# A change to a kernel

A Trainium2 kernel in raw Bass. Each change is traced through the code before it is run; then its result is given, and at the end why.

## The inputs

From the reference program:

~~~python
D_MODEL = 1024
BATCH = 1
SEQ = 256
DEPTH = 1
POOL_WINDOWS = (2, 4, 8, 16)
POOL_GROUPS = len(POOL_WINDOWS)
POOL_WIDTH = D_MODEL // 2
POOL_GROUP_DIM = POOL_WIDTH // POOL_GROUPS
ATTN_HEADS = 8
HEAD_DIM = 64
ATTN_WIDTH = ATTN_HEADS * HEAD_DIM
MOBA_BLOCK = 256
MOBA_TOPK = 3
MOBA_Q_CHUNK = 64
ROPE_THETA = 500000.0
ROT_DIM = HEAD_DIM // 4
N_BRANCHES = 2
IN_PROJ_WIDTH = POOL_WIDTH + 3 * ATTN_WIDTH + N_BRANCHES * D_MODEL
PEER_HEADS = 8
PEER_NKEYS = 128
PEER_EXPERTS = PEER_NKEYS * PEER_NKEYS
PEER_QDIM = 256
PEER_HALF = PEER_QDIM // 2
PEER_TOPK = 16
PEER_TOKEN_CHUNK = 128
EPS = 1e-6
NEG = -1e30
CHUNK = 64
N_HEADS_A = 8
N_HEADS_B = 8
D_A = N_HEADS_A * HEAD_DIM
D_B = N_HEADS_B * HEAD_DIM
D_MIX = D_A + D_B
N_LEFT_CHUNKS = 8
BAND_CHUNKS = N_LEFT_CHUNKS + 1
REL_CLIP = 128
Q_BLOCK = 128
D_FF = 2816
CONV_WIDTH = 3
LN_EPS = 1e-5
DEEPNORM_ALPHA = (2.0 * DEPTH) ** 0.25
DEEPNORM_BETA = (8.0 * DEPTH) ** -0.25
PROJ_COLS = 3 * D_A + N_HEADS_A + 3 * D_B
def setup_inputs(seed=0):
    out = dict(first_inputs(seed))
    for name, value in second_inputs(seed + 1).items():
        if name != "x":
            out[name + "_2"] = value
    return out
def setup_inputs(seed=0):
    import zlib
    import numpy as np
    out = dict(_drawn_inputs(seed))
    spreads = {}
    factors = {'b_ada': 4.549,
     'norm_mix_g': 8.0,
     'pool_scale': 3.049,
     'norm_ffn_g': 18.483,
     'norm_final_g': 2.731,
     'b_forget_2': 37.784,
     'rel_bias_2': 3.541,
     'ln1_b_2': 2.828,
     'conv_b_2': 6.493,
     'ln2_b_2': 2.839}
    for name, (base, spread) in spreads.items():
        noise = np.random.default_rng([zlib.crc32(name.encode()), seed]).standard_normal(out[name].shape)
        drawn = base * np.exp(spread * noise) if base else spread * noise
        out[name] = __import__('jax').numpy.asarray(drawn.astype(out[name].dtype))
    for name, factor in factors.items():
        out[name] = (out[name] * factor).astype(out[name].dtype)
    return out
~~~

## The kernel

This version passes the check below. Parts that the changes do not touch are left out, as marked.

~~~python
from collections import deque
from contextlib import ExitStack
import numpy as np
import concourse.bass as bass
from concourse import mybir
F32 = mybir.dt.float32
F32R = mybir.dt.float32r
U32 = mybir.dt.uint32
ALU = mybir.AluOpType
ACT = mybir.ActivationFunctionType
AX = mybir.AxisListType
P = 128
T = 256
# ... lines 14 to 17 left out
NW = 4
# ... lines 19 to 26 left out
CONST = dict(ident=128, ones=128, iota=16, eps=1, eps5=1, one=1, rot=128, cmask=384, cosm=256, sinm=256)
# ... lines 28 to 36 left out
CONST_FIRST = CONST_AT["rot"][0]
# ... lines 38 to 49 left out
CHUNKS, N_FIRST = chunk_table()
USED = ("ada", "in", "br", "out", "keys", "q", "in2", "out2", "up", "down")
QUARTERS = [(kind, i, slot, z) for kind, i, slot, nq in sorted(
    CHUNKS, key=lambda c: (USED.index(c[0]), -1 if c[0:2] == ("in2", 2) else c[1])) for z in range(nq)]
QUARTER = {(kind, i, z): q for q, (kind, i, _, z) in enumerate(QUARTERS)}
SLOT_OF = {(kind, i): slot for kind, i, slot, _ in CHUNKS}
# ... lines 56 to 77 left out
def batch_behind(n):
    return next(i for i, (b0, _) in enumerate(BATCHES) if b0 > n)
# ... lines 80 to 115 left out
class Mark:
    def __init__(self, sem, step=1):
        self.sem, self.step, self.n, self.at, self.settled = sem, step, 0, {}, False
    def put(self, name):
        self.n += self.step
        assert self.at.get(name, self.n) == self.n, name
        assert self.settled == (name in self.at), name
        self.at[name] = self.n
        return self.sem, self.step
    def of(self, name):
        return self.at[name] if self.settled else 1
    def settle(self):
        self.n, self.settled = 0, True
class Engine:
    def __init__(self, e):
        self.e, self.passed = e, {}
    def wait_ge(self, mark, name):
        n = mark.of(name)
        if self.passed.get(mark.sem.name, 0) < n:
            self.passed[mark.sem.name] = n
            self.e.wait_ge(mark.sem, n)
# ... lines 137 to 139 left out
class Banks:
# ... lines 141 to 148 left out
    def give(self, name, mark, event, *more):
        self.free.append((self.where[name], ((mark, event), *more)))
def build(nc, x_in, c_in, consts, bands_in, bmask_in, cols, relb, rows, w_ada, w_in, w_pool, w_br, w_out, w_q, keysT, uv, w_in2, w_f2,
          w_out2, w_up, w_down, out, sums):
    with ExitStack() as ctx:
        def sb(name, shape, dt=F32):
            return ctx.enter_context(nc.sbuf_tensor(name, shape, dt))
        def sem(name):
            return ctx.enter_context(nc.semaphore(name))
# ... lines 158 to 171 left out
        area = sb("area", [P, 6 * 1024])
# ... lines 173 to 187 left out
        def K(name):
            a, b = CONST_AT[name]
            return ct[:, a:b]
# ... lines 191 to 195 left out
        ident, ones = K("ident"), K("ones")
# ... lines 197 to 233 left out
        rope_of = {"q": (qT, yT), "k": (kT, small[:, :].rearrange("p (j t) -> p j t", j=4))}
# ... lines 235 to 242 left out
        row_buf = [bufs[b] for b, _ in ROW_BUFS]
        last_rows = {s: max(n for n, (b, _) in enumerate(ROW_BUFS) if b[0] == s) for s in range(NSLOT)}
# ... lines 245 to 262 left out
        gate1 = area[:, 5 * D:6 * D]
        squared = [area[:, 4 * D:5 * D], area[:, 5 * D:6 * D]]
        HALF = [slice(0, 512), slice(512, 1024)]
        by_rstd = [prob[:, 3, z * P:(z + 1) * P] for z in range(2)]
        def col(n, tt, what):
            c = 48 + 8 * tt + ("first", "sum", "squares", "part", "root", "rstd", "rstd alpha").index(what)
            return mx[:, c:c + 1]
        fz, fe, fl = small[0:8, 0:256], small[0:8, 256:512], small[0:8, 512:768]
        cum, ncum = stat[0:8, 0:256], stat[0:8, 256:512]
        hid_hi, hid_lo = three(util_r, 0, KF), three(area_r, 0, KF)
        vbuf = prob[:, :, :].rearrange("p a n -> p (a n)")[:, 0:1024].rearrange("p (a j t) -> p a j t", a=2, j=2)
        gbuf = probT[:, :, :].rearrange("p a n -> p (a n)")[:, 0:1024].rearrange("p (a j t) -> p a j t", a=2, j=2)
        cw, cb = C("cw"), C("cb")
        loaded = [Mark(sem(f"s_chunk{i}"), 16) for i in range(NW + 4)]
        half_loaded = {n: Mark(sem(f"s_half{n[0]}{n[1]}"), 16) for n in (("ada", 0), ("ada", 2), ("in", 0), ("ada", 1), ("ada", 3), ("in2", 2))}
        once = {n: Mark(sem("s_" + n), 16) for n in ("ct", "ct2", "cl", "x", "c", "bands", "wp", "wf", "rb", "bk", "gf", "g1", "b1", "g2", "b2")}
# ... lines 279 to 291 stand in the diff
        def pair(name):
            return bank(name)[:, :].rearrange("p (j t) -> p j t", j=2)
        def unit(kind, i, z):
            return ("quarter", QUARTER[kind, i, z + 1])
        def quarter_read(q):
            kind, i, _, z = QUARTERS[q]
            if (kind, i) == ("in", 0):
                return ("tokens", 0, 1)
            if (kind, i) in TOKEN_CHUNKS:
                return ("quarter", QUARTER[kind, i, 1]) if z < 2 else ("tokens", i, 1)
            if kind == "out2":
                return ("out2", i, z // 2, 1) if i == 0 else ("mix2", 1, z // 2)
            return ("quarter", q)
        def released(kind, i):
            if kind == "ada":
                return made, ("ada", i, 3)
# ... lines 308 to 310 left out
        def mask_of(att, h):
            if att == 1:
                return K("cmask")
# ... lines 314 to 326 left out
        def sync(e):
            sp = Engine(e)
            def load(n):
                kind, i, slot, _ = CHUNKS[n]
# ... lines 331 to 342 left out
                e.dma_start(slots[slot][:, 0:src.shape[-1]], src).then_inc(*loaded[slot].put((kind, i)))
            e.dma_start(csig[0:1, :], c_in).then_inc(*once["c"].put(0))
            e.dma_start(ct[:, 0:CONST_FIRST], consts[:, 0:CONST_FIRST]).then_inc(*once["ct"].put(0))
            e.dma_start(cl[:, :], cols).then_inc(*once["cl"].put(0))
            e.dma_start(x_sb[:, :, :].rearrange("p k t -> p (k t)"), x_in).then_inc(*once["x"].put(0))
            def load_half(kind, i, z):
                slot = SLOT_OF[kind, i]
                part = slice(2048 * z, 2048 * z + 2048)
                e.dma_start(slots[slot][:, part], sources[kind][i][:, part]).then_inc(
                    *(loaded[slot] if z else half_loaded[kind, i]).put((kind, i)))
# ... lines 353 to 361 left out
            e.dma_start(ct[:, CONST_FIRST:], consts[:, CONST_FIRST:]).then_inc(*once["ct2"].put(0))
            e.dma_start(wf[:, :], w_f2).then_inc(*once["wf"].put(0))
            sp.wait_ge(made, ("crow", 1))
            e.dma_start(wp, w_pool).then_inc(*once["wp"].put(0))
            for n in range(6, N_FIRST):
                if CHUNKS[n][0:2] == ("ada", 6):
                    sp.wait_ge(made, ("x low", 1, 7))
                    sp.wait_ge(done, ("tokens", 0, 1))
                    e.dma_start(bands, bands_in).then_inc(*once["bands"].put(0))
                load(n)
            sp.wait_ge(done, ("h2t", 1, 4))
            e.dma_start(g_fin[0:1, :], rows[0:1, :]).then_inc(*once["gf"].put(0))
# ... lines 374 to 378 left out
            for n in range(N_FIRST + 1, len(CHUNKS)):
                load(n)
                if CHUNKS[n][0:2] == ("in2", 3):
                    e.dma_start(util[:, 0:3072], relb).then_inc(*once["rb"].put(0))
                    e.dma_start(bmask, bmask_in).then_inc(*once["bk"].put(0))
                if CHUNKS[n][0:2] == ("up", 1):
                    sp.wait_ge(done, ("heads", 2, 7))
                    for z, name in enumerate(("g1", "b1")):
                        e.dma_start(ln1[z], rows[1 + z:2 + z, :].broadcast_to([P, D])).then_inc(*once[name].put(0))
                if CHUNKS[n][0:2] == ("up", 4):
                    sp.wait_ge(done, ("mix2", 1, 1))
                    for z, name in enumerate(("g2", "b2")):
                        e.dma_start(ln2[z], rows[3 + z:4 + z, :].broadcast_to([P, D])).then_inc(*once[name].put(0))
            for tt in range(2):
                for half in range(2):
                    sp.wait_ge(made, ("row shift", 5, tt, half))
                    e.dma_start(out[tt * P:(tt + 1) * P, HALF[half]], xt[:, tt, HALF[half]]).then_inc(
                        *stored.put((tt, half)))
# ... lines 397 to 402 stand in the diff
                pool.wait_ge(made, ("idx", tt, k // 16))
                if had is not None:
                    pool.wait_ge(done, ("rows", had))
                elif n in LATER_BUFS:
                    h = LATER_BUFS[n][1]
                    pool.wait_ge(done, ("scores", 7, 1) if h == 7 else ("q", h, 1))
                elif b == QUERIES_BUF:
                    pool.wait_ge(done, ("quarter", 39))
                elif b[0] == SLOT_OF["q", 0]:
                    pool.wait_ge(done, ("q", 1, 1) if b[1] else "half of q")
                else:
                    pool.wait_ge(done, {0: ("quarter", 35), 2: ("mix1", 1, 0), 1: ("mix1", 1, 1)}[b[0]])
                e.indirect_dma_start(out=row_buf[n], out_offset=None, in_=uv,
                                     in_offset=bass.IndirectOffsetOnAxis(ap=idx[:, tt, k:k + 1], axis=0)).then_inc(
                    *arrived[n].put(n))
            pool.wait_ge(made, "cum")
            pool.wait_ge(made, ("row gain", 3, 1, 1))
            e.dma_start(sums, cum).then_inc(*spread_sums.put("out"))
            pool.wait_ge(spread_sums, "out")
            e.dma_start(sums_of[:, :, :].rearrange("p k t -> p (k t)"),
                        sums.rearrange("(o h) t -> o (h t)", o=1).broadcast_to([P, 8 * T])).then_inc(*spread_sums.put("in"))
        def scalar(e):
            act = Engine(e)
            def split_high(*qs):
                for q in qs:
                    kind, i, slot, _ = QUARTERS[q]
                    w, _, hi = quarter(q)
                    act.wait_ge(half_loaded[kind, i] if q in (Q2, Q2 + 1) else loaded[slot], (kind, i))
# ... lines 431 to 434 left out
                    e.activation(hi, w, ACT.Copy).then_inc(*high.put(q))
            def copy_unit(name, dst, scale=1.0):
                act.wait_ge(done, name)
                e.activation(dst, pair(name), ACT.Copy, scale=scale).then_inc(*acted.put(name))
# ... lines 439 to 450 left out
            def sqrt_table(where_to):
                e.activation(mx[:, where_to:where_to + 1], K("one"), ACT.Sqrt).then_inc(*acted.put(("root table", where_to)))
            def row_squares(n, tt):
                for half, what in enumerate(("part", "squares")):
                    act.wait_ge(made, ("rows added", n, tt, half))
                    e.activation(junk[n][:, HALF[half]], xt[:, tt, HALF[half]], ACT.Square, accum_out=col(n, tt, what)).then_inc(
                        *acted.put(("row squares", n, tt, half)))
            def row_root(n, tt):
                if n in (2, 3):
                    act.wait_ge(made, ("row part", n, tt))
                act.wait_ge(acted, ("row squares", n, tt, 1))
                act.wait_ge(once["ct"], 0)
                e.activation(col(n, tt, "root"), col(n, tt, "squares"), ACT.Sqrt,
                             bias=col(n, tt, "part") if n in (2, 3) else K("eps" if n == 1 else "eps5"), scale=1.0 / D).then_inc(*acted.put(("root", n, tt)))
# ... lines 465 to 468 left out
            act.wait_ge(once["ct"], 0)
            sqrt_table(43)
            for tt in range(2):
                act.wait_ge(once["x"], 0)
                e.activation(squared[tt], xt[:, tt, :], ACT.Square, accum_out=col(1, tt, "squares")).then_inc(
                    *acted.put(("row squares", 1, tt, 1)))
            for tt in range(2):
                row_root(1, tt)
            def modulated(k):
                act.wait_ge(done, ("turned rows", 1, k // 2))
                act.wait_ge(made, ("aff1", k // 4))
                e.activation(h_sb[:, k, :], pair(("turned rows", k // 2))[:, k % 2, :], ACT.Identity,
                             bias=mod[:, k:k + 1], scale=aff[:, k:k + 1]).then_inc(*acted.put(("modulated", k)))
            def modulated_high(k):
                act.wait_ge(acted, ("modulated", k))
                e.activation(hi_r[:, k, :], h_sb[:, k, :], ACT.Copy).then_inc(*acted.put(("x high", 1, k)))
# ... lines 485 to 497 left out
            for z in (0, 2):
                copy_unit(unit("in", 1, z), qT[:, z:z + 2, :], -0.125)
                split_high(12 + z, 13 + z)
            copy_unit(unit("in", 2, 0), kT[:, 0:2, :])
            split_high(16, 17)
            copy_unit(unit("in", 2, 2), kT[:, 2:4, :])
# ... lines 504 to 508 left out
            copy_unit(unit("in", 4, 0), gates[:, 0:2, :])
            def gate_sigmoid(z):
                act.wait_ge(acted, unit("in", 5 + 2 * z, 2))
                e.activation(gates[:, 8 * z:8 * z + 8, :], gates[:, 8 * z:8 * z + 8, :], ACT.Sigmoid).then_inc(
                    *acted.put(("gate", z)))
            def xy_high(k):
                act.wait_ge(made, ("y", 1, k))
                act.wait_ge(done, ("heads", 1, 7))
                e.activation(A3r[:, 1, k, :], yT[:, k, :], ACT.Copy).then_inc(*acted.put(("xy high", k)))
            for s in range(7):
# ... lines 519 to 523 left out
                if s == 5:
                    for k in range(4):
                        act.wait_ge(acted, ("mix", k))
                        act.wait_ge(done, ("mix", 3))
                        e.activation(A3r[:, 0, k, :], pT[:, k, :], ACT.Copy).then_inc(*acted.put(("xp high", k)))
# ... lines 529 to 533 left out
                copy_unit(unit(kind, c, z), gates[:, 4 * (c - 4) + z:4 * (c - 4) + z + 2, :])
# ... lines 535 to 537 left out
                if 1 <= s <= 4:
                    g = s - 1
                    act.wait_ge(done, ("mix", g))
                    act.wait_ge(once["cl"], 0)
# ... lines 542 to 585 left out
            def forget_high():
                act.wait_ge(once["wf"], 0)
                e.activation(wf_hi, wf[:, :].rearrange("p (k n) -> p k n", k=KD), ACT.Copy).then_inc(
                    *acted.put("wf high"))
# ... lines 590 to 608 left out
            def turned_high(n, dst3, tt, half):
                act.wait_ge(done, ("turned x", n, tt, half))
                e.activation(dst3[:, 4 * half:4 * half + 4, tile[tt]],
                             bank(("turned x", n, tt, half))[:, :].rearrange("p (k t) -> p k t", k=4), ACT.Copy).then_inc(
                    *acted.put(("x high", n, tt, half)))
            for i, (b0, size) in enumerate(BATCHES):
# ... lines 615 to 639 left out
                for (h, z), (copied, _, read) in QUERY_PLAN.items():
# ... lines 641 to 660 left out
            copy_unit(unit("in2", 0, 0), qa[:, 0:2, :], -0.125)
# ... lines 662 to 664 left out
            e.activation(fe, fe, ACT.Ln, bias=K("one")[0:8, :]).then_inc(*acted.put("f log"))
            split_high(Q2 + 10, Q2 + 11)
            copy_unit(unit("in2", 0, 2), qa[:, 2:4, :], -0.125)
            copy_unit(unit("in2", 1, 0), ka[:, 0:2, :])
# ... lines 669 to 673 left out
            def attended_high(k):
                act.wait_ge(done, ("pv", 2, 2 * k + 1))
                act.wait_ge(made, ("x3", 1))
                act.wait_ge(made, ("head mask", k, 1))
                e.activation(y_hi[:, k, :], bank(("out", 2, k))[:, 0:T], ACT.Copy).then_inc(*acted.put(("y high", k)))
            for s in range(10):
# ... lines 680 to 682 left out
                if s in (1, 3):
                    copy_unit(unit(*beside2[s - 1]), qb[:, s - 1:s + 1, :], -0.125)
# ... lines 685 to 691 left out
            def centred_squares(n, tt):
# ... lines 693 to 695 left out
                e.activation(junk[4 + tt], xt[:, tt, :], ACT.Square, bias=col(n, tt, "sum"),
                             accum_out=col(n, tt, "squares")).then_inc(*acted.put(("row squares", n, tt, 1)))
# ... lines 698 to 705 left out
            def hidden_high(i):
                act.wait_ge(made, ("hidden", i))
                act.wait_ge(done, ("pv", 2, 15))
                e.activation(hid_hi[:, 2 * i:2 * i + 2, :], gbuf[:, i % 2], ACT.Copy).then_inc(*acted.put(("hid high", i)))
            def tap(i, z, dst):
                act.wait_ge(done, unit("up", i, z))
                for jj in range(2):
                    f = 2 * i + jj + (KF if z else 0)
                    if i >= 2:
                        act.wait_ge(made, ("hid low", i - 2) if z else ("hidden", i - 2))
                    e.activation(dst[:, jj, :], pair(unit("up", i, z))[:, jj, :], ACT.Identity, bias=cb[:, f:f + 1],
                                 scale=cw[:, 3 * f + 2:3 * f + 3]).then_inc(*acted.put(("tap", i, z, jj)))
# ... lines 718 to 738 left out
            act.wait_ge(made, ("hid low", 10))
# ... lines 740 to 742 left out
        def vector(e):
            dve = Engine(e)
            def split_low(*qs):
                for q in qs:
                    w, lo, hi = quarter(q)
                    dve.wait_ge(high, q)
                    e.tensor_tensor(lo, w, hi.bitcast(F32), ALU.subtract).then_inc(*low.put(q))
            def copy_unit(name, dst):
                dve.wait_ge(done, name)
                e.tensor_copy(dst, pair(name)).then_inc(*made.put(name))
            def ada(c, js=range(4)):
                for j in js:
                    dve.wait_ge(half_loaded["ada", c] if c < 4 and j < 2 else loaded[SLOT_OF["ada", c]], ("ada", c))
                    wv = slots[SLOT_OF["ada", c]][:, j * D:(j + 1) * D]
                    dve.wait_ge(made, ("crow", 1))
                    e.tensor_tensor_reduce(wv, crow, wv, 1.0, 0.0, ALU.mult, ALU.add,
                                           mod[:, 4 * c + j:4 * c + j + 1]).then_inc(*made.put(("ada", c, j)))
            def x_low(n, src3, hi3, k, span=ALL):
                dve.wait_ge(acted, ("x high", n, k))
                e.tensor_tensor(lo_r[:, k, span], src3[:, k, span], hi3[:, k, span].bitcast(F32), ALU.subtract).then_inc(
                    *made.put(("x low", n, k)))
            def four_low(name, ks):
                src3, dst3, hi3 = (pT, A3r[:, 5], A3r[:, 0]) if name == "xp" else (yT, A3r[:, 4], A3r[:, 1])
                for k in ks:
                    dve.wait_ge(acted, (name + " high", k))
                    e.tensor_tensor(dst3[:, k, :], src3[:, k, :], hi3[:, k, :].bitcast(F32), ALU.subtract).then_inc(
                        *made.put((name + " low", k)))
            def rope(name):
# ... lines 771 to 779 stand in the diff
                    dve.wait_ge(made, ("cos", name, j0))
                    e.tensor_tensor(xs, xs, ss, ALU.add).then_inc(*made.put(("roped", name, j0)))
            def normed(att, i):
                p, m = prob[:, i % 4, :], mx[:, 8 * (i % 4):8 * (i % 4) + 8]
                dve.wait_ge(acted, ("exp", att, i, 1))
                e.reciprocal(m[:, 6:8], m[:, 4:6]).then_inc(*made.put(("recip", att, i)))
                dve.wait_ge(made, ("recip", att, i))
                for tt in range(2):
                    e.tensor_scalar(p[:, cols_of[tt]], p[:, cols_of[tt]], m[:, 6 + tt:7 + tt], None, ALU.mult).then_inc(
                        *made.put(("normed", att, i, tt)))
            def masked(att, i):
                p, m = prob[:, i % 4, :], mx[:, 8 * (i % 4):8 * (i % 4) + 8]
                dve.wait_ge(done, ("heads", att, i))
                if i >= 4:
                    dve.wait_ge(done, ("turn", att, i - 4))
                dve.wait_ge(once["ct2"], 0)
# ... lines 796 to 801 left out
            def pool_gated(z):
                dve.wait_ge(done, ("quarter", 32 + z))
                dve.wait_ge(acted, ("gate", 0))
                dve.wait_ge(done, unit("in", 7, 2))
                e.tensor_tensor(merged[:, 2 * z:2 * z + 2, :], pair(("quarter", 32 + z)), gates[:, 2 * z:2 * z + 2, :],
# ... lines 807 to 810 left out
            def attended_low(k):
                dve.wait_ge(acted, ("y high", k))
# ... lines 813 to 829 left out
            def row_part(n, tt):
                dve.wait_ge(acted, ("row squares", n, tt, 0))
                e.tensor_scalar(col(n, tt, "part"), col(n, tt, "part"), 1.0 / D, K("eps"), ALU.mult, ALU.add).then_inc(
# ... lines 833 to 852 left out
            def affine1(kh):
                four = slice(4 * kh, 4 * kh + 4)
                both = mod[:, 0:16].rearrange("p (a k) -> p a k", a=2)[:, :, four]
                dve.wait_ge(once["cl"], 0)
# ... lines 857 to 875 left out
            rope("q")
# ... lines 877 to 881 left out
            rope("k")
# ... lines 883 to 914 left out
            for z in range(4):
# ... lines 916 to 918 left out
                e.tensor_tensor(g, pair(("quarter", 36 + z)), g, ALU.mult).then_inc(*made.put(("gated", 4 + z)))
# ... lines 920 to 942 left out
            def top16(key, n, val, ind, src, scratch):
# ... lines 944 to 950 left out
                for j in range(n):
                    e.match_replace(scratch[:, j, :], val[:, j, 0:8], src[:, j, :], LOWEST).then_inc(
                        *made.put((*key, "rest", j)))
                yield
                for j in range(n):
                    dve.wait_ge(made, (*key, "rest", j))
                    e.max(val[:, j, 8:16], scratch[:, j, :]).then_inc(*made.put((*key, "second", j)))
                yield
                for j in range(n):
                    dve.wait_ge(made, (*key, "second", j))
                    e.max_index(ind[:, j, 8:16], val[:, j, 8:16], scratch[:, j, :]).then_inc(*made.put((*key, "at2", j)))
                yield
            def route(tt, h0, nh, mem):
# ... lines 964 to 972 left out
                for h in range(nh):
                    e.tensor_tensor(cand[:, h, :].rearrange("p (a c) -> p a c", a=16),
                                    sv4[:, h, 0, :].unsqueeze(2).broadcast_to([P, 16, 16]),
                                    sv4[:, h, 1, :].unsqueeze(1).broadcast_to([P, 16, 16]), ALU.add).then_inc(
# ... lines 977 to 989 left out
                for z, pos in ((0, hi), (1, lo)):
                    yield
                    dve.wait_ge(made, (*key, "lo") if z == 0 else (*key, "picked", 0))
                    e.tensor_tensor(hot[:, 0:nh], pos[:, 0:nh, :].unsqueeze(3).broadcast_to(four),
                                    K("iota").unsqueeze(1).unsqueeze(1).broadcast_to(four), ALU.is_equal).then_inc(
                        *made.put((*key, "hot", z)))
                    dve.wait_ge(made, (*key, "hot", z))
                    e.tensor_tensor(hot[:, 0:nh], hot[:, 0:nh], si4[:, 0:nh, z, :].unsqueeze(2).broadcast_to(four),
# ... lines 998 to 1009 left out
                e.tensor_tensor(g3, cv[:, 0:nh, :], cv[:, 0:nh, 0:1].broadcast_to([P, nh, 16]), ALU.subtract).then_inc(
# ... lines 1011 to 1017 left out
                e.tensor_tensor(g3, g3, mx[:, 40:40 + nh].unsqueeze(2).broadcast_to([P, nh, 16]), ALU.mult).then_inc(
                    *made.put(("gw", tt, h0 + nh - 1)))
                yield
            def advance(steps, n):
                for _ in range(n):
                    next(steps, None)
            routing = (step for group in ROUTES for step in route(*group, area[:, 4096:6144]))
# ... lines 1025 to 1037 left out
            def x3_again(tt):
                dve.wait_ge(made, ("row rstd alpha", 3, tt))
                e.tensor_scalar(xt[:, tt, :], xg[3][:, tt, :], col(3, tt, "rstd alpha"), None, ALU.mult).then_inc(
                    *made.put(("x3", tt)))
            def turned_low(n, hi3, lo3, tt, half):
                dve.wait_ge(acted, ("x high", n, tt, half))
                e.tensor_tensor(lo3[:, 4 * half:4 * half + 4, tile[tt]],
                                bank(("turned x", n, tt, half))[:, :].rearrange("p (k t) -> p k t", k=4),
                                hi3[:, 4 * half:4 * half + 4, tile[tt]].bitcast(F32), ALU.subtract).then_inc(
                    *made.put(("x low", n, tt, half)))
            for i, (b0, size) in enumerate(BATCHES):
                tt, k0 = divmod(b0, 128)
                if b0 == 124:
                    dve.wait_ge(acted, "wf high")
                    e.tensor_tensor(wf_lo, wf[:, :].rearrange("p (k n) -> p k n", k=KD), wf_hi.bitcast(F32),
                                    ALU.subtract).then_inc(*made.put("wf low"))
# ... lines 1054 to 1099 left out
            e.tensor_tensor_scan(cum, ones[0:8, 0:1].broadcast_to([8, T]), fl, 0.0, ALU.mult, ALU.add).then_inc(
# ... lines 1101 to 1105 left out
            copy_unit(unit("in2", 1, 2), ka[:, 2:4, :])
            def head_mask(h):
                for tt in range(2):
                    dve.wait_ge(acted, ("own sums", 1))
                    dve.wait_ge(spread_sums, "in")
                    e.scalar_tensor_tensor(mask_of(2, h)[:, cols_of[tt]], sums_of[:, h, 0:P + P * tt],
                                           mx[:, 32 + 8 * tt + h:33 + 8 * tt + h], K("cmask")[:, cols_of[tt]], ALU.add,
# ... lines 1113 to 1115 left out
            for s in range(10):
# ... lines 1117 to 1122 left out
                if s in (2, 4):
                    copy_unit(unit(*beside2[s - 1]), kb[:, s - 2:s, :])
# ... lines 1125 to 1128 left out
                if s in (2, 4):
                    four = slice(2 * s - 4, 2 * s)
                    dve.wait_ge(once["rb"], 0)
                    dve.wait_ge(once["bk"], 0)
                    e.tensor_tensor(bm[:, four, :], bmask.unsqueeze(1).broadcast_to([P, 4, 384]), bm[:, four, :],
# ... lines 1134 to 1177 left out
            dve.wait_ge(once["g1"], 0)
            dve.wait_ge(done, ("pv", 2, 15))
            dve.wait_ge(once["b1"], 0)
            row_sum(4, 0, "mix2", range(2), (made, ("x3", 0)))
            row_mean(4, 0)
            row_centre(4, 0, ln1[0])
            row_sum(4, 1, "mix2", (0,), (made, ("x3", 1)))
# ... lines 1185 to 1194 left out
            def hidden_low(i):
                dve.wait_ge(acted, ("hid high", i))
                e.tensor_tensor(hid_lo[:, 2 * i:2 * i + 2, :], gbuf[:, i % 2], hid_hi[:, 2 * i:2 * i + 2, :].bitcast(F32),
                                ALU.subtract).then_inc(*made.put(("hid low", i)))
            def conv(i, z, dst):
                v = pair(unit("up", i, z))
                for m in (1, 0):
                    sh = 2 - m
                    for jj in range(2):
                        f = 2 * i + jj + (KF if z else 0)
                        dve.wait_ge(acted, ("tap", i, z, 1))
                        if m == 0:
                            dve.wait_ge(made, ("conv1", i, z, jj))
                        e.scalar_tensor_tensor(dst[:, jj, sh:T], v[:, jj, 0:T - sh], cw[:, 3 * f + m:3 * f + m + 1],
                                               dst[:, jj, sh:T], ALU.mult, ALU.add).then_inc(
                            *made.put(("conv1" if m else "conv", i, z, jj)))
# ... lines 1211 to 1231 left out
            dve.wait_ge(once["g2"], 0)
            dve.wait_ge(once["b2"], 0)
            dve.wait_ge(done, unit("up", 10, 2))
# ... lines 1235 to 1239 left out
        def tensor(e):
            pe = Engine(e)
            banks = Banks(where)
            def group(name):
                return ps[banks.take(pe, name)]
            def wait_low(q):
                pe.wait_ge(low, q)
            def passes(q, x):
                _, lo, hi = quarter(q)
                return (hi, x[0]), (hi, x[1]), (lo, x[0])
            def columns(kind, i, z, x, x_ready, freed, emptied=None):
                name = unit(kind, i, z)
                o = group(name)
                for jj in range(2):
                    q = QUARTER[kind, i, z + jj]
                    wait_low(q)
                    for k in range(KD):
                        for event in x_ready(k):
                            pe.wait_ge(made, event)
                        for n, (w, r) in enumerate(passes(q, x)):
                            ins = e.matmul(o[:, jj * T:(jj + 1) * T], w[:, k, :], r[:, k, :], start=(k == 0 and n == 0),
                                           stop=(k == KD - 1 and n == 2))
                    ins.then_inc(*done.put(("quarter", q)))
                banks.give(name, freed, emptied or name)
            def tokens(kind, i, z, x, x_ready, tiles=range(2)):
                if z == 0:
                    for tt in tiles:
                        group(("tokens", i, tt))
# ... lines 1268 to 1273 left out
                wait_low(q)
                wait_low(q + 1)
                for tt in tiles:
                    o = ps[where["tokens", i, tt]][:, z * P:(z + 2) * P].rearrange("p (q n) -> p q n", q=2)
                    for k in range(KD):
                        for event in x_ready(k):
                            pe.wait_ge(made, event)
                        for n, (w, r) in enumerate(((wh, x[0]), (wh, x[1]), (wl, x[0]))):
                            ins = e.matmul(o, r[:, k, tt * P:(tt + 1) * P], w[:, k, :, :], start=(k == 0 and n == 0),
                                           stop=(k == KD - 1 and n == 2))
                    if tt == 0 and z == 0:
                        ins.then_inc(*done.put(("quarter", q)))
                    elif z == 0:
                        ins.then_inc(*done.put(("quarter", q + 1)))
                    else:
                        ins.then_inc(*done.put(("tokens", i, tt)))
# ... lines 1290 to 1303 stand in the diff
                o = [group(("heads", att, i + a)) for a in range(2)]
                for tt in range(2):
                    for a in range(2):
                        r = slice(64 * a, 64 * a + 64)
                        ins = e.matmul(o[a][:, cols_of[tt]], q3[r, j, tile[tt]], k3[r, j, 0:P + P * tt], start=(tt == 0),
                                       stop=(tt == 1))
                        if tt == 1:
                            ins.then_inc(*done.put(("heads", att, i + a)))
                for a in range(2):
                    banks.give(("heads", att, i + a), made, ("masked", att, i + a, 1))
            def turn(att, i):
                o = group(("turn", att, i))
                pe.wait_ge(made, ("normed", att, i, 1))
                for a in range(3):
                    ins = e.transpose(o[:, a * P:(a + 1) * P], prob[:, i % 4, a * P:(a + 1) * P], ident)
                ins.then_inc(*done.put(("turn", att, i)))
                banks.give(("turn", att, i), acted, ("turned", att, i))
            def pair_values(att, i):
                _, _, v3, _, h = head_of(att, i)
                o = group(("out", att, i // 2))
# ... lines 1324 to 1331 left out
                banks.give(("out", att, i // 2), made, ("y", att, i // 2))
            def turned_rows(tt):
                pe.wait_ge(made, ("row diagonal", 1, tt))
                for j in range(4):
                    if tt == 0:
                        group(("turned rows", j))
                    for k in (2 * j, 2 * j + 1):
                        ins = e.matmul(pair(("turned rows", j))[:, k % 2, tile[tt]], xt[:, tt, k * P:(k + 1) * P],
                                       by_rstd[tt], start=True, stop=True)
                    ins.then_inc(*done.put(("turned rows", tt, j)))
                    if tt == 1:
                        banks.give(("turned rows", j), acted, ("modulated", 2 * j + 1))
            def turned_x1(tt):
                pe.wait_ge(made, ("row diagonal", 2, tt))
                for half in range(2):
                    o = group(("turned x1", tt, half))
# ... lines 1348 to 1351 left out
                    banks.give(("turned x1", tt, half), made if half else acted, ("shifted", tt, 4 * half + 3))
            def spread(name, row, half):
                o = group((name, half))
                e.matmul(o[:, :], ones[0:1, :], row[0:1, HALF[half]], start=True, stop=True).then_inc(
                    *done.put((name, half)))
            pe.wait_ge(once["ct"], 0)
            pe.wait_ge(once["c"], 0)
            for half in range(2):
                spread("c row", csig, half)
                banks.give(("c row", half), made, ("crow", half))
            for tt in range(2):
                turned_rows(tt)
            xs = hi_r, lo_r
            mixer = [group(("tokens", 0, tt)) for tt in range(2)]
            w = slots[SLOT_OF["in", 0]].rearrange("p (k n) -> p k n", k=KD)
            for k0 in (0, 4):
                pe.wait_ge(loaded[SLOT_OF["in", 0]] if k0 else half_loaded["in", 0], ("in", 0))
                for tt in range(2):
                    for k in range(k0, k0 + 4):
                        pe.wait_ge(acted, ("modulated", k))
                        ins = e.matmul(mixer[tt][:, :], h_sb[:, k, tile[tt]], w[:, k, :], start=(k == 0), stop=(k == KD - 1))
                    if k0 == 4:
                        ins.then_inc(*done.put(("tokens", 0, tt)))
            for tt in range(2):
                banks.give(("tokens", 0, tt), acted, ("u", tt))
            columns("in", 1, 0, xs, lambda k: [("x low", 1, k)], acted)
# ... lines 1378 to 1389 stand in the diff
            pe.wait_ge(made, ("roped", "k", 0))
            def branch(br, z):
                name, x_hi, x_lo = (("xp low", A3r[:, 0], A3r[:, 5]), ("xy low", A3r[:, 1], A3r[:, 4]))[br]
                q = QUARTER["br", br, z]
                o = group(("quarter", q))
                wait_low(q)
                for k in range(4):
                    pe.wait_ge(made, (name, k))
                    for jj in range(2):
                        for n, (w, x3) in enumerate(passes(q, (x_hi, x_lo))):
                            ins = e.matmul(o[:, jj * T:(jj + 1) * T], w[:, k, jj * P:(jj + 1) * P], x3[:, k, :],
                                           start=(jj == 0 and k == 0 and n == 0), stop=(jj == 1 and k == 3 and n == 2))
                ins.then_inc(*done.put(("quarter", q)))
                banks.give(("quarter", q), made, ("gated", 4 * br + z))
            for i in range(7):
# ... lines 1405 to 1417 left out
                if i < 4:
                    o = group(("window", i))
                    pe.wait_ge(once["bands"], 0)
# ... lines 1421 to 1424 left out
                    banks.give(("window", i), acted, ("window", i))
                if 1 <= i < 5:
                    g = i - 1
                    o = group(("mix", g))
                    pe.wait_ge(once["wp"], 0)
# ... lines 1430 to 1432 left out
                    banks.give(("mix", g), acted, ("mix", g))
            for z in range(4):
                branch(0, z)
            for half in range(2):
                o = group(("gate1", half))
                pe.wait_ge(made, "mod2")
                for k in range(4):
                    c = 16 + 4 * half + k
                    ins = e.matmul(o[:, k * P:(k + 1) * P], mod[:, c:c + 1].broadcast_to([P, P]), ident, start=True,
                                   stop=True)
                ins.then_inc(*done.put(("gate1", half)))
                banks.give(("gate1", half), acted, ("gate1", half))
            for z in range(4):
                branch(1, z)
            def mixed(tt, half, ks=range(KD)):
                if ks[0] == 0:
                    group(("mix1", tt, half))
                o = ps[where["mix1", tt, half]]
                w = slots[SLOT_OF["out", half]].rearrange("p (k n) -> p k n", k=KD)
                pe.wait_ge(loaded[SLOT_OF["out", half]], ("out", half))
# ... lines 1453 to 1455 left out
                if ks[-1] == KD - 1:
                    ins.then_inc(*done.put(("mix1", tt, half)))
                    banks.give(("mix1", tt, half), made, ("gated rows", 2, tt, half))
            def query_piece(h, tt, k):
                c = h // 2
                w = slots[SLOT_OF["q", c]].rearrange("p (k n) -> p k n", k=KD)
                pe.wait_ge(loaded[SLOT_OF["q", c]], ("q", c))
                if k == 0:
                    group(("q", h, tt))
                pe.wait_ge(made if k >= 4 else acted, ("shifted", tt, k))
                for jj in range(2):
                    z = 2 * (h % 2) + jj
                    ins = e.matmul(bank(("q", h, tt))[:, jj * P:(jj + 1) * P], w[:, k, z * P:(z + 1) * P], h_sb[:, k, tile[tt]],
                                   start=(k == 0 and jj == 0), stop=(k == KD - 1 and jj == 1))
                if k == KD - 1:
                    ins.then_inc(*done.put(("q", h, tt)))
                    banks.give(("q", h, tt), acted, ("q", h, tt))
            def tile_queries(h, tt):
                w = slots[SLOT_OF["q", 0]].rearrange("p (k n) -> p k n", k=KD)
                o = group(("q", h, tt))
                pe.wait_ge(loaded[SLOT_OF["q", 0]], ("q", 0))
                for k in range(KD):
                    pe.wait_ge(made if k >= 4 else acted, ("shifted", tt, k))
                    for jj in range(2):
                        z = 2 * h + jj
                        ins = e.matmul(o[:, jj * P:(jj + 1) * P], w[:, k, z * P:(z + 1) * P], h_sb[:, k, tile[tt]],
                                       start=(k == 0 and jj == 0), stop=(k == KD - 1 and jj == 1))
                ins.then_inc(*done.put(("q", h, tt)))
                banks.give(("q", h, tt), acted, ("q", h, tt))
            def second_tile_queries():
                w = slots[SLOT_OF["q", 0]].rearrange("p (k n) -> p k n", k=KD)
                o = [group(("q", h, 1)) for h in range(EARLY_HEADS)]
                for k in range(KD):
                    pe.wait_ge(made if k >= 4 else acted, ("shifted", 1, k))
                    for h in range(EARLY_HEADS):
                        for jj in range(2):
                            z = 2 * h + jj
                            ins = e.matmul(o[h][:, jj * P:(jj + 1) * P], w[:, k, z * P:(z + 1) * P], h_sb[:, k, tile[1]],
                                           start=(k == 0 and jj == 0), stop=(k == KD - 1 and jj == 1))
# ... lines 1495 to 1498 left out
                for h in range(EARLY_HEADS):
                    banks.give(("q", h, 1), acted, ("q", h, 1))
            def tile_scores(h, tt):
                o = group(("scores", h, tt))
                pe.wait_ge(loaded[SLOT_OF["keys", 0]], ("keys", 0))
# ... lines 1504 to 1508 left out
                banks.give(("scores", h, tt), acted, ("scores", h, tt))
            def turned_h2(tt, k0):
                o = group(("h2t", tt, k0))
# ... lines 1512 to 1516 left out
                banks.give(("h2t", tt, k0), acted, ("h2t", tt, k0))
            def gate2_row(half):
                o = group(("gate2", half))
                pe.wait_ge(made, "mod gate2")
                for k in range(4):
                    c = 40 + 4 * half + k
                    ins = e.matmul(o[:, k * P:(k + 1) * P], mod[:, c:c + 1].broadcast_to([P, P]), ident, start=True,
                                   stop=True)
                ins.then_inc(*done.put(("gate2", half)))
                banks.give(("gate2", half), acted, ("gate2", half))
            def gain_row(half):
                pe.wait_ge(once["gf"], 0)
                spread("gain", g_fin, half)
                banks.give(("gain", half), acted, ("gain", half))
# ... lines 1531 to 1544 left out
            def turned_x(n, tt):
                pe.wait_ge(made, ("row diagonal", n, tt))
                for half in range(2):
                    pe.wait_ge(made, ("row gain", n, tt, half))
                    o = group(("turned x", n, tt, half))
# ... lines 1550 to 1553 left out
                    banks.give(("turned x", n, tt, half), made, ("x low", n, tt, half))
            def turned_x4(tt):
                for half in range(2):
                    pe.wait_ge(made, ("row normed", 4, tt, half))
                    o = group(("turned x", 4, tt, half))
# ... lines 1559 to 1562 left out
                    banks.give(("turned x", 4, tt, half), made, ("x low", 4, tt, half))
            for n in range(256):
# ... lines 1565 to 1567 left out
                if k == 0:
                    acc = [group(("acc", tt, half)) for half in range(2)]
# ... lines 1570 to 1577 left out
                if k == 127:
                    for half in range(2):
                        banks.give(("acc", tt, half), made, ("gated rows", 3, tt, half))
# ... lines 1581 to 1585 left out
                for (h, z), (_, scored, _) in QUERY_PLAN.items():
# ... lines 1587 to 1594 left out
            def both(k):
                return [("x low", 3, 0, k // 4), ("x low", 3, 1, k // 4)]
            def first_values(z, part):
                q = QUARTER["in2", 2, z]
                if (z, part) == (0, 0):
                    group(("tokens", 2, 0))
# ... lines 1601 to 1603 left out
                if part == 0:
                    for half in range(2):
                        pe.wait_ge(made, ("x low", 3, 0, half))
                    pe.wait_ge(high, q)
                    pe.wait_ge(high, q + 1)
# ... lines 1609 to 1618 left out
                if (z, part) == (2, 1):
                    banks.give(("tokens", 2, 0), made, ("v", 2, 0))
# ... lines 1621 to 1628 left out
            o = group("forget")
            pe.wait_ge(made, "wf low")
# ... lines 1631 to 1635 left out
            banks.give("forget", made, "fz")
# ... lines 1637 to 1639 left out
            def out2(c, half, tt, ks):
                if (c, ks[0]) == (0, 0):
                    group(("mix2", tt, half))
# ... lines 1643 to 1654 left out
                if (c, ks[-1]) == (1, 3):
                    ins.then_inc(*done.put(("mix2", tt, half)))
                    banks.give(("mix2", tt, half), made, ("row sum", 4, tt, half))
                elif ks[-1] == 3:
                    ins.then_inc(*done.put(("out2", c, half, tt)))
            pe.wait_ge(acted, unit("in2", 0, 2))
            pe.wait_ge(acted, unit("in2", 1, 0))
            o = group("own sums")
# ... lines 1663 to 1666 left out
            banks.give("own sums", acted, ("own sums", 1))
            pe.wait_ge(made, unit("in2", 1, 2))
            for s in range(9):
                if s in (4, 6):
                    pe.wait_ge(acted, unit(*beside2[s - 4]))
                    pe.wait_ge(made, unit(*beside2[s - 3]))
# ... lines 1673 to 1705 left out
            def ready(k):
                return [("x low", 4, 0, k // 4), ("x low", 4, 1, k // 4)]
# ... lines 1708 to 1710 left out
            for tt in range(2):
                for half in range(2):
                    group(("down", tt, half))
            def down(k, tt, halves):
                q = QUARTER["down", k // 4, k % 4]
                _, wl, wh = quarter(q)
                wait_low(q)
                pe.wait_ge(made, ("hid low", k // 2))
# ... lines 1719 to 1733 left out
        for mark in marks:
# ... lines 1735 to 1737 left out
        def _(e):
            sync(e)
        @block.gpsimd
        def _(e):
            gpsimd(e)
        @block.scalar
        def _(e):
            scalar(e)
        @block.vector
        def _(e):
            vector(e)
        @block.tensor
        def _(e):
            tensor(e)
def constants():
    c = np.zeros((P, CONST_N), np.float32)
    def put(name, v):
        a, b = CONST_AT[name]
        c[:, a:b] = v
    i = np.arange(P)
    put("ident", np.eye(P))
    put("ones", 1.0)
    put("one", 1.0)
    put("eps", 1e-6)
    put("eps5", 1e-5)
    own = np.where(i[None, :] <= i[:, None], 0.0, FAR)
    put("cmask", np.concatenate([own, np.zeros((P, P)), own], 1))
    s = np.arange(T)
    inv = np.float32(500000.0) ** (-np.arange(8, dtype=np.float32) / np.float32(8))
    ang = s.astype(np.float32)[:, None] * inv.astype(np.float32)[None, :]
    cos, sin = np.cos(ang).T, np.sin(ang).T
    cosm, sinm, rot = np.ones((P, T)), np.zeros((P, T)), np.zeros((P, P))
# ... lines 1770 to 1776 stand in the diff
    put("sinm", sinm)
    put("rot", rot)
    put("iota", np.arange(16)[None, :])
    return c
def bands():
    s, t = np.arange(T)[:, None], np.arange(T)[None, :]
    out = []
    for w in (2, 4, 8, 16):
        m = np.where((s <= t) & (s > t - w), 1.0 / np.minimum(t + 1, w), 0.0) - (s == t)
        out += [m[0:P, :], m[P:T, P:T]]
    return np.concatenate(out, axis=1).astype(np.float32)
def band_mask():
    i, s = np.arange(P), np.arange(T)
    return np.concatenate([np.where(i[None, :] // 64 <= i[:, None] // 64, 0.0, FAR),
                           np.where(s[None, :] // 64 <= (P + i[:, None]) // 64, 0.0, FAR)], 1).astype(np.float32)
# ... lines 1792 to 1854 left out
~~~

## The check

Each version is built for the chip and then run in the instruction-level simulator with its race detector on. The run must end, and the outputs must be finite and agree with the reference within bounds. A version can fail by a data race, a semaphore race, a deadlock, NaN or inf, wrong values, a read of memory that it has not written, or a refusal by the build. The simulator fills memory that was never written with NaN and refuses most reads of bytes that still belong to an earlier tile. The race detector takes semaphore waits and drains, with what follows from them, as order. Queue order serves between TensorE's matmuls and transposes, except in the row-tile case below; on another engine it does not order a compute instruction's write after an earlier compute instruction's read, whatever the distance. It also counts as data races, when nothing orders them, two engines on one PSUM bank and 32-partition quadrant, reads included; two matmuls from different row tiles of one tiling mode into one bank and quadrant; and two Pool instructions in which different Q7 cores both read or both write the same 16 partitions, the cores being counted from each operand's start partition. A wait on an engine's compute instruction covers its earlier compute instructions. Most reads of SBUF or PSUM bytes last written under another tensor's name are refused, padding included.

## Change 1, to the kernel above

~~~diff
--- before.py
+++ after.py
@@ -279,13 +279,15 @@
         arrived_in = {b: Mark(sem(f"s_rows{b[0]}{b[1]}"), 16) for b in bufs}
         arrived = [arrived_in[b] for b, _ in ROW_BUFS]
         spread_sums = Mark(sem("s_sums"), 16)
+        swapped = {name: Mark(sem(f"s_swapped_{name}"), 16) for name in ("q", "k")}
+        cleared = Mark(sem("s_cleared"))
         stored = Mark(sem("s_stored"), 16)
         high = Mark(sem("s_high"))
         low = Mark(sem("s_low"))
         done = Mark(sem("s_pe"))
         acted = Mark(sem("s_act"))
         made = Mark(sem("s_dve"))
-        marks = [*loaded, *half_loaded.values(), *once.values(), *arrived_in.values(), spread_sums, stored, high, low, done, acted, made]
+        marks = [*loaded, *half_loaded.values(), *once.values(), *arrived_in.values(), spread_sums, *swapped.values(), cleared, stored, high, low, done, acted, made]
         where = {}
         def bank(name):
             return ps[where.get(name, 0)]
@@ -397,6 +399,19 @@
             sp.wait_ge(stored, (1, 1))
         def gpsimd(e):
             pool = Engine(e)
+            pool.wait_ge(acted, ("row squares", 1, 1, 1))
+            for name in ("q", "k"):
+                e.memset(rope_of[name][1], 0.0).then_inc(*cleared.put(name))
+            def swap(name):
+                x3, scratch = rope_of[name]
+                pool.wait_ge(cleared, name)
+                for h in (0, 64):
+                    for a, b in ((h, h + 8), (h + 8, h)):
+                        e.dma_start(scratch[a:a + 8], x3[b:b + 8]).then_inc(*swapped[name].put((a, b)))
+            pool.wait_ge(acted, unit("in", 1, 2))
+            swap("q")
+            pool.wait_ge(acted, unit("in", 2, 2))
+            swap("k")
             for n in range(256):
                 tt, k = divmod(n, 128)
                 b, had = ROW_BUFS[n]
@@ -771,9 +786,9 @@
                 x3, scratch = rope_of[name]
                 for j0 in (0, 2):
                     xs, ss = x3[:, j0:j0 + 2, :], scratch[:, j0:j0 + 2, :]
-                    dve.wait_ge(done, ("rope", name, j0))
+                    dve.wait_ge(swapped[name], (72, 64))
                     dve.wait_ge(once["ct2"], 0)
-                    e.tensor_tensor(ss, pair(("rope", name, j0)), K("sinm").unsqueeze(1).broadcast_to([P, 2, T]),
+                    e.tensor_tensor(ss, ss, K("sinm").unsqueeze(1).broadcast_to([P, 2, T]),
                                     ALU.mult).then_inc(*made.put(("sin", name, j0)))
                     e.tensor_tensor(xs, xs, K("cosm").unsqueeze(1).broadcast_to([P, 2, T]), ALU.mult).then_inc(
                         *made.put(("cos", name, j0)))
@@ -1290,14 +1305,6 @@
                 if z == 2:
                     for tt in tiles:
                         banks.give(("tokens", i, tt), acted if kind == "in" else made, ("v", i, tt))
-            def rope(name):
-                x3, _ = rope_of[name]
-                for j0 in (0, 2):
-                    o = group(("rope", name, j0))
-                    for jj in range(2):
-                        ins = e.matmul(o[:, jj * T:(jj + 1) * T], K("rot"), x3[:, j0 + jj, :], start=True, stop=True)
-                    ins.then_inc(*done.put(("rope", name, j0)))
-                    banks.give(("rope", name, j0), made, ("sin", name, j0))
             def pair_scores(att, i):
                 q3, k3, _, _, h = head_of(att, i)
                 j = h // 2
@@ -1378,12 +1385,10 @@
             columns("in", 1, 2, xs, lambda k: [], acted)
             columns("in", 2, 0, xs, lambda k: [], acted)
             pe.wait_ge(acted, unit("in", 1, 2))
-            rope("q")
             columns("in", 2, 2, xs, lambda k: [], acted)
             tokens("in", 3, 0, xs, lambda k: [])
             pe.wait_ge(acted, unit("in", 2, 0))
             pe.wait_ge(acted, unit("in", 2, 2))
-            rope("k")
             tokens("in", 3, 2, xs, lambda k: [])
             columns("in", 4, 0, xs, lambda k: [], acted)
             pe.wait_ge(made, ("roped", "q", 0))
@@ -1770,7 +1775,7 @@
     for h in (0, 64):
         for m in range(8):
             cosm[h + m], cosm[h + 8 + m] = cos[m], cos[m]
-            sinm[h + m], sinm[h + 8 + m] = sin[m], sin[m]
+            sinm[h + m], sinm[h + 8 + m] = -sin[m], sin[m]
             rot[h + 8 + m, h + m] = -1.0
             rot[h + m, h + 8 + m] = 1.0
     put("cosm", cosm)
~~~

### Trace

1. The hunks in order.
- Marks: adds DMA marks `swapped["q"]` and `swapped["k"]` with step 16, and `cleared` with step 1. All three join `marks`.
- `gpsimd`: after one `acted` wait it clears both scratch buffers (`yT` and the view of `small`). It then starts four 8-partition DMAs per name.
- DVE `rope`: waits on `swapped[name]`, and the first operand becomes `ss` in SBUF instead of a PSUM bank.
- PE: deletes `def rope`, with four bank groups and four `done` events.
- PE: deletes both calls.
- `constants`: `sinm` is negative on rows h..h+7.

2. Marks. Three semaphores are added. The printed ones are 8 `loaded`, 6 half, 15 `once`, one per row buffer and a handful more, well below 256. `put` asserts that each name is new in the first pass and known in the second. The names are ("q","k") in `cleared` and (0,8),(8,0),(64,72),(72,64) in each `swapped`, with no duplicate. Membership in `marks` lets `settle` zero their counts. `pool.wait_ge(cleared, "q")` is 1 and "k" is 2. The values for `swapped` are 16, 32, 48, 64.

3. Does `dve.wait_ge(swapped[name], (72, 64))` wait for all four DMAs? The loop takes h=0 with (0,8),(8,0), then h=64 with (64,72),(72,64), so the named event is the last at 64. Four DMAs add 16 each, 64 in all, so 64 is reached only when every one is complete. The Trainium skill's DMA page warns that partial counts over several DMAs in flight on one semaphore prove nothing; no partial count is used here. q and k have separate semaphores. j0=0 waits for 64, and j0=2 finds `passed` already at 64.

4. Is the rotation right? Old: `matmul(o, K("rot"), x3)` gives out[i] = sum over p of rot[p,i]·x[p]. With `rot[h + 8 + m, h + m] = -1.0`, out[h+m] = -x[h+8+m]; with `rot[h + m, h + 8 + m] = 1.0`, out[h+8+m] = x[h+m].
New: `scratch[a:a + 8]` takes `x3[b:b + 8]`. For a=0, b=8, scratch[m] = x[8+m], multiplied by -sin[m]. For a=8, b=0, scratch[8+m] = x[m], multiplied by +sin[m]. The middle trip a=64, b=72 and the last a=72, b=64 act likewise. The sign moved into `sinm` exactly once, and `sinm` is printed in use only in `rope`. All four j slices travel in each DMA (4·256 floats). Values agree.

5. Rows outside the swapped ones: `sinm` is 0 there, but NaN times 0 would be NaN. `e.memset(rope_of[name][1], 0.0)` covers all 128 partitions and all 1024 columns of each scratch. Row 16 therefore reads 0·0, and row 8 a DMA value. No byte that the DVE reads in `ss` is unwritten.

6. Memset against DMA. Both write partitions 0..15 and 64..79. `pool.wait_ge(cleared, name)` stands before the DMAs, so the memset is finished. The two memsets touch different buffers, both starting at partition 0, so the Q7 cores keep the same partitions. The DVE is ordered behind the memset through `cleared`, then the DMA, then `swapped`.

7. Source of the DMA. qT is written by `copy_unit(unit("in", 1, z), qT[:, z:z + 2, :], -0.125)` for z=0 and 2. Pool waits for `unit("in", 1, 2)`, the later of the two on ACT, which covers the earlier. kT is the same with `unit("in", 2, 2)`. The reverse hazard is `e.tensor_tensor(xs, xs, K("cosm")...)` overwriting x3 while a DMA reads it. The wait at 64 precedes it, so the reads are finished, including the j=2,3 slices that the j0=0 trip does not touch.

8. What did the scratch buffers hold before the early memset? The old first write was a DVE operation in `rope`; the memset may run much sooner. The definition of yT is left out. `four_low` writes A3r[:, 4] from yT, which suggests, without proving, an in-place use of area block 4, the home of `squared[0]`. Under that reading the ACT Square writes the block, and `pool.wait_ge(acted, ("row squares", 1, 1, 1))` covers both Square instructions, tt=0 included.
For `small`, the printed names are fz, fe and fl in the second layer, all after rope. Anything live across rope (such as crow, if `ada` continues past it, or the windows' inputs) cannot lie in either buffer, since the old `rope` overwrote all 1024 columns. A value that dies before rope, such as csig, could; its placement is not printed. No printed line conflicts.

9. The DVE operands. `ss, ss, sinm` has two SBUF inputs, both starting at partition 0, so the different-quadrant hang of the Trainium skill's Vector page does not apply. Output and first input have the same address and pattern, with no shifted overlap. The following add is behind `made ("cos", name, j0)`, a later DVE instruction than the sin product, so both are finished. `ct2` is still awaited before `sinm` and `cosm`.

10. Legality of the DMAs. They are SBUF to SBUF, eight partitions in dim 0 and later dims within a row, issued from Pool. The skill gives SWDGE no refusal for this, and a cast, if a dtype differed, is legal on that path. A memset on Pool into SBUF is legal. Whether yT is a view or a tensor object is left out; the memset receives it unsliced, which leaves a small build question.

11. Deadlock? Pool waits first on ACT row squares, which need x and the constants. Then it waits for `unit("in", 1, 2)`, from PE `columns("in", 1, 2, ...)`, issued before PE waits for `made ("roped", "q", 0)`. It then waits for `unit("in", 2, 2)`, from the columns call also before both roped waits. ACT copies these units without any roped wait in the printed lines. The gathers that follow on Pool wait for routing indices, much later. The new needs of DVE `rope` are events earlier in PE order than the deleted ones. No cycle.

12. Removed PE groups. Each took a bank and gave it on `made ("sin", ...)`. Both take and give go, so the pool of banks stays balanced. The body of `take` is left out. If it takes oldest first, a neighbouring group now receives a bank released earlier, and distant groups keep the same giver; each give carries its own release event in any case. `where` and the `done` counts are rebuilt in the settling pass. No printed line refers to ("rope", ...) any more.
Could another DVE write have relied on the wait for PE's rope? The waits are named per event and skipped only if `passed` is high enough, so a named wait skipped before is now emitted. The x3 overwrite, the one directly tied to it, is closed in step 7.

13. Weighing. Values match, every scratch byte is initialized, and the DMA reads and writes are bracketed by full-count waits. The riskiest new access is the early Pool memset of yT and `small`, ahead of the old DVE order. For the q scratch, on the inferred layout, `pool.wait_ge(acted, ("row squares", 1, 1, 1))` closes it; for `small`, no printed earlier user exists. The remaining doubt is unprinted aliasing, which would give a data race. The forecast is a pass.

Verdict before the run: it passes the check (chance of passing: 80 in 100).

### Result

The version passed the check.

## Why change 1 passed

A near version failed with a data race:

~~~text
RaceCondition: Single-core race (core 0)
WRITE(area) without proper synchronization with prior op WRITE(area) which is Pool instruction #5, but this WRITE is only synchronized with Pool instructions through #4.
Prior Instruction I-187 :  PL Memset out=[dt.float32@area_set+4096:[[6144, 128], [1, 1024]]] mode=Const constant=0  update:S[s_cleared]++1
Current Instruction I-1242 : ACT Activation wait:S[s_x]>=16 out=[dt.float32@area_set+4096:[[6144, 128], [1, 1024]], dt.float32@mx_set+50:[[64, 128], [1, 1]]] in=[dt.float32@x_sb_set:[[2048, 128], [1, 1024]], 0, 1, 0] func=ActivationFunctionType.Square  update:S[s_act]++1
~~~

From that version to this one:

~~~diff
--- before.py
+++ after.py
@@ -400,4 +400,5 @@
         def gpsimd(e):
             pool = Engine(e)
+            pool.wait_ge(acted, ("row squares", 1, 1, 1))
             for name in ("q", "k"):
                 e.memset(rope_of[name][1], 0.0).then_inc(*cleared.put(name))
~~~

The likeliest break was the early Pool memset. `rope_of["q"][1]` is `yT`, and in the near version's message its memset I-187 covers `area_set+4096`, 1024 columns: `area[:, 4*D:5*D]`, which is `squared[0]`. The ACT Square I-1242 writes those bytes, waits only for `S[s_x]>=16`, and nothing there ordered it with the memset.

The added line is `pool.wait_ge(acted, ("row squares", 1, 1, 1))`. It names the second Square (tt=1), and the stated check lets a wait on an engine's compute instruction cover its earlier compute instructions, so the first Square is finished too. The memset then follows both. In the kernel before the change no memset existed: the first printed write of the rope scratch was the DVE product, behind PE `done` events that themselves follow the Squares through the modulated rows.

The rest holds by code. `pool.wait_ge(cleared, name)` puts the DMAs after the memset. `dve.wait_ge(swapped[name], (72, 64))` asks for 64, which is all four DMAs at 16 each, so the DVE reads finished rows, and the cosine product cannot overwrite a source still being read. The sign that `rot` carried moved once into `sinm`. The deciding rule, that two writes of the same bytes on different engines need synchronization between them, comes from the message.

On a chip. No chip run of this version is shown, and a pass in the simulator leaves that open.

The trace in hindsight. The forecast was right. Steps 8 and 13 decided it, naming the early memset as the riskiest access and the row-squares wait as its cover. Step 8 rested on a left-out definition of `yT`; the message confirms its guess that it is block 4 of `area`. It also left `small` open, with earlier users unprinted; the passing run reported no race there. Step 10's question about the unsliced memset is settled, since the build accepted it. Step 12 guessed at the left-out `take`; the pass is consistent with it but does not show the order. The trace named no second fault.

To carry over. When a scratch buffer gets an earlier first write on another engine, look for every older writer of the same bytes under other view names, here `squared[0]`, and find the wait that orders each one before it.
